# A change to a kernel

A Trainium2 kernel in raw Bass. Each change is traced through the code before it is run; then its result is given, and at the end why.

## The inputs

From the reference program:

~~~python
D_MODEL = 1024
BATCH = 1
SEQ = 128
DEPTH = 4
DEC_BATCH = 1
DEC_SEQ = 1024
PAST_LEN = 128
GRID_W = 64
N_MIXERS = 3
D_INNER = D_MODEL
RMS_EPS = 1e-6
RWKV_HEAD = 64
RWKV_HEADS = D_INNER // RWKV_HEAD
DECAY_LORA = 64
ICL_LORA = 64
GN_EPS = 64e-5
HEAD_DIM = 64
N_HEADS = D_INNER // HEAD_DIM
KV_HEADS = 4
Q_PER_KV = N_HEADS // KV_HEADS
ROPE_FREQS = HEAD_DIM // 4
ROPE_BASE = 10000.0
Q_BLOCK = 128
ATTN_IN_COLS = (N_HEADS + 2 * KV_HEADS) * HEAD_DIM + D_INNER
CONV_W = 3
N_LAYERS_A = (DEPTH + 2) // 3
N_LAYERS_B = (DEPTH + 1) // 3
N_LAYERS_C = DEPTH // 3
kernel_name = 'hybrid_rwkv7_gqa_shortconv_diffusion_step'
~~~

The reference program's inputs, by name, type and shape:

~~~text
x_prompt: float32 [1, 128, 1024]
x_sample: float32 [1, 1024, 1024]
state_rwkv: float32 [1, 2, 2, 16, 64, 64]
cache_k: float32 [1, 1, 128, 4, 64]
cache_v: float32 [1, 1, 128, 4, 64]
c: float32 [1, 1024]
c_ctx: float32 [1024]
norm_pre: float32 [4, 1024]
norm_post: float32 [4, 1024]
w_ada: float32 [4, 1024, 3072]
b_ada: float32 [4, 3072]
rwkv_mu: float32 [2, 6, 1024]
rwkv_w_in: float32 [2, 4, 1024, 1024]
rwkv_decay0: float32 [2, 2, 1024]
rwkv_decay1: float32 [2, 2, 1024, 64]
rwkv_decay2: float32 [2, 2, 64, 1024]
rwkv_icl0: float32 [2, 2, 1024]
rwkv_icl1: float32 [2, 2, 1024, 64]
rwkv_icl2: float32 [2, 2, 64, 1024]
rwkv_k_k: float32 [2, 1024]
rwkv_k_a: float32 [2, 1024]
rwkv_r_k: float32 [2, 16, 64]
rwkv_gn_w: float32 [2, 1024]
rwkv_gn_b: float32 [2, 1024]
rwkv_w_out: float32 [2, 1024, 1024]
attn_w_in: float32 [1, 1024, 2560]
attn_q_norm: float32 [1, 64]
attn_k_norm: float32 [1, 64]
attn_w_out: float32 [1, 1024, 1024]
conv_w_in: float32 [1, 1024, 4096]
conv_w: float32 [1, 3, 1024]
conv_b: float32 [1, 1024]
conv_w_out: float32 [1, 1024, 1024]
~~~

## The kernel

This version passes the check below. Parts that the changes do not touch are left out, as marked.

~~~python
from contextlib import ExitStack
import math
import numpy as np
import concourse.bass as bass
from concourse import mybir
from concourse.alu_op_type import AluOpType as ALU
ACT = mybir.ActivationFunctionType
F32 = mybir.dt.float32
F32R = mybir.dt.float32r
P = 128
D = 1024
NB = D // P
# ... lines 13 to 19 left out
HD = 64
# ... lines 21 to 23 left out
WSLOTS = 2
# ... lines 25 to 29 left out
def build(nc, io, layers=(0, 1, 2, 3)):
    g = Core()
    g.io = io
# ... lines 33 to 44 left out
        g.slab, g.slab_r = sb_both("w_slab", [P, WSLOTS, NB * P])
# ... lines 46 to 48 left out
        g.stage, g.stage_r = sb_both("stage", [P, 2, T])
        g.ones = sb("ones", [P, P])
        g.ident = sb("ident", [P, P])
# ... lines 52 to 57 left out
        g.ps = ctx.enter_context(nc.psum_tensor("ps", [P, 8, 512], F32))
        n = NB * T
        g.big = [g.arena[:, i * n:(i + 1) * n].rearrange("p (b t) -> p b t", b=NB) for i in range(4)]
# ... lines 61 to 110 left out
    io = g.io
# ... lines 112 to 121 left out
        rows = [g.arena[:, at + i * 512:at + (i + 1) * 512] for i in range(2)]
# ... lines 123 to 127 left out
        block = ctx.enter_context(nc.Block())
        @block.sync
        def _(sp):
            sp.dma_start(cond, io["cond"]).then_inc(cond_ok, 16)
            sp.dma_start(g.ident[:, :], io["ident"]).then_inc(ident_in, 16)
            def group(i):
                for t in range(ADA_TILES):
                    s = ADA_TILES * (i % 2) + t
                    sp.dma_start(wa[s], io["w_ada"][ADA_TILES * i + t]).then_inc(wa_in[i % 2], 16)
            group(0)
            group(1)
            sp.dma_start(g.chan[:, :], io["chan"]).then_inc(loaded, 16)
            sp.dma_start(g.x[:, :, :], io["x"]).then_inc(loaded, 16)
            sp.dma_start(g.ones[:, :], io["ones"]).then_inc(loaded, 16)
            sp.dma_start(g.head_ones[:, :], io["head_ones"]).then_inc(loaded, 16)
            for i in range(2, ADA_GROUPS):
                sp.wait_ge(rows_mm, i - 1)
                group(i)
            sp.wait_ge(loaded, 64)
        @block.scalar
        def _(act):
            act.wait_ge(cond_ok, 16)
            nc.scalar.activation(sig, cond, ACT.Sigmoid).then_inc(sig_ok, 1)
            act.wait_ge(set_ok, 4)
            for i in range(ADA_GROUPS):
                act.wait_ge(rows_mm, i + 1)
                if i >= 2:
                    act.wait_ge(cols_mm, i - 1)
                for t in range(ADA_TILES):
                    at_ = 32 * t
                    nc.scalar.copy(rows[i % 2][at_:at_ + 2, :], g.ps[at_:at_ + 2, i % 2, :]).then_inc(rows_sb, 1)
# ... lines 159 to 219 left out
def phase_prenorm(nc, g, layer):
# ... lines 221 to 225 left out
    with ExitStack() as ctx:
# ... lines 227 to 229 left out
        block = ctx.enter_context(nc.Block())
        if MIXER[layer] == 0 and layer:
            @block.sync
            def _(sp):
                sp.dma_start(g.x_kept[1], g.x[:, :, :]).then_inc(x_st, 16)
                sp.wait_ge(x_st, 16)
        @block.scalar
        def _(act):
            for b in range(NB):
                if b >= 2:
                    act.wait_ge(sq_used, b - 1)
                nc.scalar.activation(sq[b % 2], g.x[:, b, :], ACT.Square).then_inc(sq_ok, 1)
            act.wait_ge(ms_ok, 1)
            nc.scalar.activation(root, ms, ACT.Ln).then_inc(root_ok, 1)
            act.wait_ge(root_ok, 1)
            nc.scalar.activation(rstd, root, ACT.Exp, scale=-0.5).then_inc(rstd_ok, 1)
            for b in range(NB):
                act.wait_ge(tmp_ok, b + 1)
                for c, a0, a1 in token_ranges():
                    nc.scalar.activation(h[:, b, a0:a1], tmp[:, b, a0:a1], ACT.Identity, bias=ada[:, b, c:c + 1],
                                         scale=ada[:, 8 + b, c:c + 1]).then_inc(h_ok, 1)
            act.wait_ge(h_ok, 2 * NB)
        @block.tensor
        def _(pe):
            norm_matmuls(pe, g, sq, sq_ok, sq_used, 0)
        @block.vector
        def _(dve):
            dve.wait_ge(sq_used, NB)
            nc.vector.tensor_scalar(as3(ms), slot_view(g.ps[:, 0:3, :]), 1.0 / D, RMS_EPS, ALU.mult, ALU.add).then_inc(ms_ok, 1)
            dve.wait_ge(rstd_ok, 1)
            for b in range(NB):
                nc.vector.tensor_tensor(tmp[:, b, :], g.x[:, b, :], rstd, op=ALU.mult).then_inc(tmp_ok, 1)
            dve.wait_ge(tmp_ok, NB)
def load_slabs(sp, g, first, count, slab_in, proj_done, n0=0):
    def one(n, s, free=True):
        if free:
            sp.wait_ge(proj_done, n - WSLOTS + 1)
        src = g.io["w"][bass.ds(first - n0 + n, 1)].rearrange("o p k -> (o p) k")
        sp.dma_start(g.slab[:, s, :], src).then_inc(slab_in[s], 16)
# ... lines 269 to 279 left out
    while n < end:
        one(n, n % WSLOTS)
        n += 1
def multiply(pe, g, rhs, slot, bank, done):
    for k in range(NB):
        for c in range(CH):
            mm = pe.matmul(g.ps[:, bank + c, 0:CW], g.slab[:, slot, k * P:(k + 1) * P], rhs[:, k, c * CW:(c + 1) * CW],
                           start=k == 0, stop=k == NB - 1)
# ... lines 288 to 303 stand in the diff
        dve.wait_ge(rows_high_ok, k + 1)
        nc.vector.tensor_tensor(g.big_r[low][:, k, :], g.big[low][:, k, :], g.big_r[high][:, k, :], op=ALU.subtract).then_inc(rows_ok, 1)
def multiply_split(pe, g, high, low, slot, bank, done, rows_ok=None):
    w_high, w_low = g.stage_r[:, slot, 0:D], g.slab_r[:, slot]
# ... lines 308 to 316 left out
def project(pe, g, rhs, count, n0, slab_in, evacuated, proj_done, split=None):
    def one(n, u):
# ... lines 319 to 322 left out
        else:
            pe.wait_ge(slab_in[s], 16 * (n // WSLOTS + 1) if isinstance(n, int) else (n - s) * (16 // WSLOTS) + 16)
# ... lines 325 to 346 left out
W_RWKV = 34
# ... lines 348 to 355 left out
def strided(ap, off, *dims, rows=slice(0, P)):
    base = ap[rows]
    return bass.AP(base.tensor, base.offset + off, [list(base.ap[0])] + [list(d) for d in dims])
RWKV_MATS = (("decay", 4, 1), ("rate", 5, 1), ("key", 1, NB), ("receptance", 0, NB), ("value", 2, NB), ("gate", 3, NB))
def phase_rwkv_project(nc, g, layer, j):
# ... lines 361 to 369 left out
    back = [[g.big[1][:, 3 * i + k, :] for k in range(3)] for i in range(2)]
    prod = [kk[1], g.big[0][:, 0, :]]
    half_mu, rest_mu = [g.stage[:, i, D:D + 48] for i in range(2)]
    bonus = [g.big[0][:, 1 + i, :] for i in range(2)]
# ... lines 374 to 379 stand in the diff
    rates_in = dict(zip([*range(RCP + 2, RCP + 7), VAL + 1, VAL + 2, VAL + 3, VAL + 5], range(NB + 1)))
    rates_in.update({GATE + b: NB + b + 1 for b in range(NB - 1)})
# ... lines 382 to 394 left out
    with ExitStack() as ctx:
        sem = Sems(nc, ctx)
        mu_ok, edge_ok, pre_ok, half_ok, xx_ok, lora_xs_ok, xs_ok, hi_ok, lo_ok, high_ok, low_ok = sem(
            "mu_ok", "edge_ok", "pre_ok", "half_ok", "xx_ok", "lora_xs_ok", "xs_ok", "hi_ok", "lo_ok", "high_ok", "low_ok")
        proj_done, rows_free, norm_mm, rate_mm, sum_mm = sem("proj_done", "rows_free", "norm_mm", "rate_mm", "sum_mm")
        copied, sq_ok, root_ok, inv_ok, rate_ok, sig_ok = sem("copied", "sq_ok", "root_ok", "inv_ok", "rate_ok", "sig_ok")
        max_ok, kk_ok, rk_ok, asum_ok, t_ok, p_ok, silu_ok, bonus_ok, up_in, turn_ok = sem(
            "max_ok", "kk_ok", "rk_ok", "asum_ok", "t_ok", "p_ok", "silu_ok", "bonus_ok", "up_in", "turn_ok")
        slab_in, stored, rate_st, kk_st, silu_st, bonus_st, kr_in, v_in = [
            [sem(f"{n}{i}") for i in range(2)]
            for n in ("slab_in", "stored", "rate_stored", "kk_stored", "silu_stored", "bonus_stored", "kr_in", "v_in")]
        block = ctx.enter_context(nc.Block())
        blocks = lambda b, arr: g.scan_in[b::NB, arr].rearrange("t p n -> p t n")
        tiled = lambda ap: ap.rearrange("p (t n) -> p t n", n=P)
# ... lines 409 to 417 stand in the diff
            def load_kr(b):
                sp.wait_ge(stored[b % 2], 16 * (5 + b // 2))
                if b >= 2:
                    sp.wait_ge(p_ok, b - 1)
                else:
                    sp.wait_ge(xs_ok, 3 * NB + 3 * b + 2)
                for k, arr in enumerate((A_K, A_R)):
                    sp.dma_start(tiled(back[b % 2][k]), blocks(b, arr)).then_inc(kr_in[b % 2], 16)
            def load_v(b):
                sp.wait_ge(stored[b % 2], 16 * (9 + b // 2))
                if b >= 2:
                    sp.wait_ge(bonus_ok, CH * (b - 1))
                else:
                    sp.wait_ge(xs_ok, 3 * NB + 3 * b + 3)
                sp.dma_start(tiled(back[b % 2][2]), blocks(b, A_V)).then_inc(v_in[b % 2], 16)
# ... lines 433 to 438 left out
            slab(0)
# ... lines 440 to 455 stand in the diff
                        load_kr(b + 1)
                    store_gate(b - 1)
                    if b + 1 < NB:
                        load_v(b + 1)
# ... lines 460 to 467 left out
        def _(pe):
            def lora_down(n):
                pe.wait_ge(slab_in[n], 16)
# ... lines 471 to 478 left out
            def first_keys():
                pe.wait_ge(slab_in[0], 32)
                pe.wait_ge(copied, 1)
                for k in range(NB):
                    pe.wait_ge(xs_ok, k + 1)
# ... lines 484 to 489 left out
            def slab(n, m, between):
                s = n % 2
                pe.wait_ge(low_ok, n - 2)
                if n > GATE + 1:
                    pe.wait_ge(silu_ok, n - GATE - 1)
# ... lines 495 to 537 left out
            def sums(b, c):
# ... lines 539 to 541 left out
                pe.matmul(g.ps[:, bank(("sum", b, c)), 0:CW], g.head_ones[:, :], prod[b % 2][:, chunk(c)], start=True, stop=True).then_inc(sum_mm, 1)
# ... lines 543 to 562 left out
        def _(act):
            def high_rows(m, k):
                act.wait_ge(xs_ok, NB * (m - 2) + k + 1)
                A.copy(high[:, k, :], low[:, k, :]).then_inc(hi_ok, 1)
            def copy_out(n):
# ... lines 568 to 573 left out
                if KEY + 2 <= n < RCP + 2:
                    act.wait_ge(kk_ok, n - KEY - 1)
                A.copy(as3(e), slot_view(g.ps[:, 3 * (n % 2):3 * (n % 2) + 3, :])).then_inc(copied, 1)
# ... lines 577 to 607 left out
            def high_slab_of(n):
                act.wait_ge(slab_in[n % 2], 16 * (n // 2 + 1))
                act.wait_ge(proj_done, n - 1)
                A.copy(g.stage_r[:, n % 2, 0:D], g.slab[:, n % 2]).then_inc(turn_ok, 1)
# ... lines 612 to 631 left out
            A.copy(strided(xx[:, 0, :], 0, (T, NB), (CTX, 2)), strided(h[:, 0, :], 1, (T, NB), (CTX, 2))).then_inc(edge_ok, 1)
            A.copy(strided(xx[:, 0, :], CTX - 1, (T, NB), (LAT, 2)), strided(h[:, 0, :], CTX - 2, (T, NB), (LAT, 2))).then_inc(edge_ok, 1)
# ... lines 634 to 645 left out
            A.copy(as3(lora[1]), slot_view(g.ps[:, 3:6, :])).then_inc(copied, 1)
# ... lines 647 to 673 left out
            high_slab_of(GATE + 1)
            for b in range(NB):
                if b < NB - 1:
                    for c in range(CH):
                        rates(NB + b + 1, c)
# ... lines 679 to 693 stand in the diff
                if n >= W_RWKV:
# ... lines 695 to 701 stand in the diff
                dve.wait_ge(pre_ok, NB * m + k + 1)
                V.scalar_tensor_tensor(out, xx[:, k, :], half_mu[:, 8 * r + k:8 * r + k + 1], out, op0=ALU.mult, op1=ALU.add).then_inc(ok, 1)
            def rows_of(m, k):
                if k < NB - 1:
                    dve.wait_ge(rows_free, (NB - 1) * (m - 1) + k + 1)
                else:
                    dve.wait_ge(proj_done, first[m])
                V.scalar_tensor_tensor(low[:, k, :], xx[:, k, :], ch(g, "mu", 48 * j + 8 * RWKV_MATS[m][1] + k), h[:, k, :],
                                       op0=ALU.mult, op1=ALU.add).then_inc(xs_ok, 1)
            def low_rows(m, k):
                dve.wait_ge(hi_ok, NB * (m - 2) + k + 1)
                V.tensor_tensor(low_r[:, k, :], low[:, k, :], high[:, k, :], op=ALU.subtract).then_inc(lo_ok, 1)
# ... lines 714 to 718 left out
            def unit_keys(b):
                dve.wait_ge(inv_ok, b + 1)
# ... lines 721 to 726 stand in the diff
                for k in range(2, NB):
                    rows_of(m, k)
# ... lines 729 to 734 stand in the diff
                V.scalar_tensor_tensor(rb, rb, ch(g, "r_k", 8 * j + b), kb, op0=ALU.mult, op1=ALU.mult).then_inc(rk_ok, 1)
# ... lines 736 to 756 left out
                V.tensor_tensor(bonus[b % 2][:, chunk(c)], g.ps[:, bank(("sum", b, c)), 0:CW], back[b % 2][2][:, chunk(c)],
                                op=ALU.mult).then_inc(bonus_ok, 1)
# ... lines 759 to 773 left out
            for b in range(NB):
                if b < NB - 1:
                    dve.wait_ge(rows_free, NB - 1 + b + 1)
                else:
                    dve.wait_ge(proj_done, KEY + 1)
                low_rows(2, b)
            for n in range(KEY, W_RWKV):
# ... lines 781 to 817 left out
                if m == 2 and 1 <= b <= 4:
                    for i in (2 * b - 2, 2 * b - 1):
                        V.scalar_tensor_tensor(xx[:, i, :], xx[:, i, :], 0.5, h[:, i, :], op0=ALU.mult, op1=ALU.subtract).then_inc(xx_ok, 1)
# ... lines 821 to 827 left out
PAIRS = NT * NB // 2
CTX_PAIRS = NB // 2
HALVES = (slice(0, HD), slice(HD, P))
# ... lines 831 to 839 left out
def phase_scan(nc, g, j):
    io = g.io
# ... lines 842 to 849 left out
    reset, gram_mask, level_mask, pair_mask, y1, w_all = [const[:, lay[n]:] for n in ("reset", "gram", "level", "pair", "y1", "w")]
    bits = lambda ap: ap.bitcast(mybir.dt.uint32)
    raw = [take(5 * 512) for _ in range(2)]
# ... lines 853 to 859 left out
    xt = [take(512) for _ in range(2)]
# ... lines 861 to 867 left out
    ps = g.ps[:, :, :].rearrange("p b n -> p (b n)")
    ALL = slice(0, P)
    V, A = nc.vector, nc.scalar
    U8 = [(d, s) for d in range(2) for s in range(2)]
    tau = lambda d, step: step if d == 0 else 1 - step
    lx = lambda d, p, s: d * 256 + p * P + s * HD
    wk = lambda k: w_all[:, (k - 1) * 512:]
# ... lines 875 to 877 left out
    with ExitStack() as ctx:
# ... lines 879 to 881 left out
        gram_mm, init_mm, u_mm, x_mm, t_mm, rhs_mm, sa_mm, st_mm, y_mm, tok_mm, rv_mm = sem(
            "gram_mm", "init_mm", "u_mm", "x_mm", "t_mm", "rhs_mm", "sa_mm", "st_mm", "y_mm", "tok_mm", "rv_mm")
        g_ok, y1_ok, xa_ok, t1_ok, xt_ok, w_ok, rhs_ok, saa_ok, sav_ok, sum_ok, sm_ok, y_ok, tok_ok, tokv_ok, rv_ok = sem(
# ... lines 885 to 887 left out
        block = ctx.enter_context(nc.Block())
# ... lines 889 to 943 left out
        def _(pe):
            def gram(q, t):
# ... lines 946 to 952 left out
                else:
                    pe.wait_ge(y1_ok, 2 * q + 1)
                for u in range(4):
                    for h in range(2):
                        mm = pe.matmul(strided(ps, (3 + h) * 512 + u * P, (1, P)),
                                       strided(bk[q % 2], u * 256 + t * P, (1, P), rows=HALVES[h]),
                                       strided(ar[q % 4], u * 256 + t * P, (1, P), rows=HALVES[h]), start=True, stop=True)
                        if u == 3:
                            mm.then_inc(gram_mm, 1)
            def inverse_start(q):
                pe.wait_ge(y1_ok, 2 * q + 2)
                if q:
                    pe.wait_ge(w_ok, 10 * q)
# ... lines 966 to 973 stand in the diff
                    pe.wait_ge(xt_ok, 5 * q)
                for h in range(2):
                    for p in range(2):
                        mm = pe.matmul(strided(ps, (1 + p) * 512, (1, 256), rows=HALVES[h]), g.ident[HALVES[p], HALVES[p]],
                                       strided(y1, h * 256, (1, 256), rows=HALVES[p]), start=True, stop=True)
# ... lines 979 to 985 stand in the diff
                    for h in range(2):
                        for p in range(2):
# ... lines 988 to 1018 stand in the diff
                pe.wait_ge(g_ok, 4 * q + 4)
                pe.wait_ge(y1_ok, 2 * q + 2)
                if q:
                    pe.wait_ge(sum_ok, 2 * q - 2)
                for u in range(4):
                    mm = pe.transpose(strided(ps, 3 * 512 + u * P, (1, P)), strided(vraw[q % 4], u * P, (1, P)), g.ident[:, :])
# ... lines 1025 to 1061 left out
            def chain_sa(c, step):
                pe.wait_ge(rhs_ok, 2 * c + step + 1)
                pe.wait_ge(xt_ok, 5 * c + 5)
# ... lines 1065 to 1098 left out
            for q in range(PAIRS + 1):
                here, chain, nxt = q < PAIRS, q >= 1, q + 1 < PAIRS
                c = q - 1
                if here:
                    inverse_start(q)
                if chain:
                    chain_rhs(c, 0)
                if here:
# ... lines 1107 to 1145 stand in the diff
                act.wait_ge(raw_in[q % 2], 96 * (q // 2 + 1))
                if q == 0:
# ... lines 1148 to 1150 left out
                for s in range(2):
                    b = 2 * slot(q) + s
                    A.activation(strided(kd, s * P, (256, 2), (1, P)), strided(raw[q % 2], 512 + s * P, (256, 2), (1, P)), ACT.Identity,
                                 bias=less[:, b:b + 1], scale=ch(g, "k_a", 8 * j + b)).then_inc(t_ok, 1)
            def exps(q):
# ... lines 1156 to 1159 left out
                for out, src, sign in (
# ... lines 1161 to 1163 left out
                    (er[:, 256:512], d0[:, 256:512], DECAY_SCALE),
                    (fac[q % 4][:, 0:8], strided(cum, HD - 1, (HD, 8)), -DECAY_SCALE),
# ... lines 1166 to 1176 stand in the diff
                    if q >= 2:
                        act.wait_ge(st_mm, 2 * q - 2)
                    for t in range(2):
                        A.copy(sav[q % 2][HALVES[t], t * 512:t * 512 + 512], ps[HALVES[t], 3 * 512:4 * 512]).then_inc(tok_ok, 1)
                else:
                    act.wait_ge(tok_mm, 3 * q + 2)
                    A.copy(tok[q % 2][:, 0:512], ps[:, 4 * 512:5 * 512]).then_inc(tok_ok, 1)
            def copy_values(q):
                act.wait_ge(rv_mm, q + 1)
                if q >= 2:
                    act.wait_ge(rhs_ok, 2 * q - 2)
                A.copy(strided(rv[q % 2], 0, (HD, 2), (P, 4), (1, HD)), strided(ps, 3 * 512, (512, 2), (HD, 4), (1, HD))).then_inc(rv_ok, 1)
# ... lines 1189 to 1196 stand in the diff
                       strided(ps, 5 * 512, (512, 2), (HD, 2), (1, HD), rows=HALVES[1 - step])).then_inc(saa_ok, 1)
            def chain_y(c, step):
# ... lines 1199 to 1201 left out
                A.copy(strided(ys[c % 2], step * HD, (256 + (1 - 2 * step) * HD, 2), (P, 2), (1, HD)),
# ... lines 1203 to 1206 left out
            for q in range(PAIRS + 1):
                here, chain, nxt, nxt2 = q < PAIRS, q >= 1, q + 1 < PAIRS, q + 2 < PAIRS
                c = q - 1
                if here:
                    act.wait_ge(init_mm, 2 * q + 1)
                    A.copy(x, ps[:, 0:512]).then_inc(xa_ok, 1)
                if nxt:
                    exps(q + 1)
                if here:
# ... lines 1216 to 1240 stand in the diff
                if here:
                    copy_t(q, 5)
        @block.vector
        def _(dve):
            def decay(q):
# ... lines 1246 to 1248 left out
                V.tensor_tensor_scan(cum, reset[:, 0:512], raw[q % 2][:, 0:512], 0.0, op0=ALU.mult, op1=ALU.add).then_inc(cum_ok, 1)
            def decay_before(q):
                dve.wait_ge(cum_ok, q + 1)
                V.tensor_tensor(d0, cum, raw[q % 2][:, 0:512], op=ALU.subtract).then_inc(d0_ok, 1)
            def rate(q):
                if q:
                    dve.wait_ge(b_ok, q)
                V.scalar_tensor_tensor(bb, raw[q % 2][:, 2048:2560], -1.0, raw[q % 2][:, 512:1024], op0=ALU.mult, op1=ALU.mult).then_inc(bb_ok, 1)
            def key(q):
                dve.wait_ge(t_ok, 2 * q + 2)
                V.tensor_tensor(kd, kd, raw[q % 2][:, 1536:2048], op=ALU.mult).then_inc(kd_ok, 1)
# ... lines 1260 to 1272 left out
                                strided(ab, P, (256, 4), (HD, 2), (1, HD)), op=ALU.mult).then_inc(k_ok, 1)
            def decayed_r(q):
# ... lines 1275 to 1297 stand in the diff
                                      strided(ps, p * 512, (HD, 2), (n, HD // n), (1, n))).then_inc(w_ok, 1)
            def copy_tokens(q):
# ... lines 1300 to 1308 left out
            def chain_sa(c, step):
                dve.wait_ge(sa_mm, 2 * c + step + 1)
                V.tensor_copy(strided(sav[c % 2], (1 - step) * 512 + 256, (HD, 2), (P, 2), (1, HD), rows=HALVES[step]),
                              strided(ps, 5 * 512 + P, (512, 2), (HD, 2), (1, HD), rows=HALVES[step])).then_inc(sav_ok, 1)
# ... lines 1313 to 1331 left out
            for q in range(2):
# ... lines 1333 to 1336 left out
                if q == 0:
                    decayed_a(q)
                    decayed_b(q)
# ... lines 1340 to 1346 stand in the diff
                here, chain, nxt, nxt2 = q < PAIRS, q >= 1, q + 1 < PAIRS, q + 2 < PAIRS
                c = q - 1
                if here:
                    dve.wait_ge(init_mm, 2 * q + 2)
                    V.tensor_copy(strided(xt[q % 2], 0, (P, 2), (256, 2), (1, P)),
# ... lines 1352 to 1366 left out
                if nxt:
# ... lines 1368 to 1370 left out
                    chain_state(c, 0)
                if here:
# ... lines 1373 to 1386 stand in the diff
                    chain_state(c, 1)
                if nxt:
                    if q + 1 == CTX_PAIRS:
                        dve.wait_ge(init_in, 32)
                if here and q:
# ... lines 1392 to 1398 left out
        def _(pool):
            nc.gpsimd.memset(st_ctx, 0.0).then_inc(zero_ok, 1)
            nc.gpsimd.tensor_scalar(less, ch(g, "k_a", 8 * j, 8), -1.0, 1.0, ALU.mult, ALU.add).then_inc(less_ok, 1)
def phase_rwkv_finish(nc, g, j):
# ... lines 1403 to 1407 left out
    V, A = nc.vector, nc.scalar
    with ExitStack() as ctx:
# ... lines 1410 to 1413 left out
        block = ctx.enter_context(nc.Block())
# ... lines 1415 to 1417 left out
        def _(sp):
            for b in range(NB):
                if b >= 4:
                    sp.wait_ge(out_ok, b - 3)
                yf, yb, bonus, gate = [ap.rearrange("p (t n) -> p t n", n=P) for ap in sets[b % 4]]
                for dst, d in ((yf, 0), (yb, 1)):
                    sp.dma_start(dst, g.scan_y[d, b::NB].rearrange("t p n -> p t n")).then_inc(y_in[b % 4], 16)
                for dst, arr in ((bonus, A_BONUS), (gate, A_G)):
                    sp.dma_start(dst, g.scan_in[b::NB, arr].rearrange("t p n -> p t n")).then_inc(rest_in[b % 4], 16)
# ... lines 1427 to 1453 left out
        def _(act):
            def squares(b):
                for c in range(CH):
                    act.wait_ge(yc_mm, CH * b + c + 1)
                    if b >= 2:
                        act.wait_ge(var_mm, CH * (b - 2) + c + 1)
                    A.activation(sq[b % 2][:, chunk(c)], g.ps[:, y_bank(b, c), 0:CW], ACT.Square).then_inc(sq_ok, 1)
            squares(0)
            squares(1)
            for b in range(NB):
                root = sets[b % 4][1]
                if b >= 2:
                    squares(b)
                for c in range(CH):
                    r = CH * b + c
                    act.wait_ge(var_mm, r + 1)
                    A.activation(root[:, chunk(c)], g.ps[:, var_bank(b, c), 0:CW], ACT.Ln, bias=g.eps[:, 0:1], scale=1.0 / HD).then_inc(ln_ok, 1)
                act.wait_ge(ln_ok, CH * (b + 1))
                A.activation(root, root, ACT.Exp, scale=-0.5).then_inc(inv_ok, 1)
        @block.vector
        def _(dve):
            def finish(b):
                t, root, bonus, gate = sets[b % 4]
                dve.wait_ge(inv_ok, b + 1)
                for c in range(CH):
                    V.scalar_tensor_tensor(t[:, chunk(c)], g.ps[:, y_bank(b, c), 0:CW], ch(g, "gn_w", 8 * j + b), root[:, chunk(c)],
                                           op0=ALU.mult, op1=ALU.mult).then_inc(yn_ok, 1)
                dve.wait_ge(yn_ok, CH * (b + 1))
                dve.wait_ge(rest_in[b % 4], 32 * (b // 4 + 1))
                V.scalar_tensor_tensor(t, t, ch(g, "gn_b", 8 * j + b), bonus, op0=ALU.add, op1=ALU.add).then_inc(sum_ok, 1)
                dve.wait_ge(sum_ok, b + 1)
                V.tensor_tensor(og[:, b, :], t, gate, op=ALU.mult).then_inc(out_ok, 1)
            V.scalar_tensor_tensor(center, g.head_ones[:, :], -1.0 / HD, g.ident[:, :], op0=ALU.mult, op1=ALU.add).then_inc(center_ok, 1)
            for b in range(NB):
                finish(b)
            dve.wait_ge(out_ok, NB)
# ... lines 1490 to 1497 left out
def phase_attention_project(nc, g):
# ... lines 1499 to 1502 left out
    base = w_base("attn")
    V, A = nc.vector, nc.scalar
    QK = NB + 2
    with ExitStack() as ctx:
        sem = Sems(nc, ctx)
        v_in, tab_in, ctx_in, v_mm, v_ok, out_st, proj_done, sq_ok, norm_mm, rot_mm, ms_ok, root_ok, inv_ok, c_ok, s_ok, t_ok, q_ok, sig_ok, silu_ok, qw_ok = sem(
            "v_in", "tab_in", "ctx_in", "v_mm", "v_ok", "out_st", "proj_done", "sq_ok", "norm_mm", "rot_mm", "ms_ok", "root_ok",
            "inv_ok", "c_ok", "s_ok", "t_ok", "q_ok", "sig_ok", "silu_ok", "qw_ok")
        slab_in = [sem(f"slab_in{i}") for i in range(WSLOTS)]
        block = ctx.enter_context(nc.Block())
# ... lines 1513 to 1515 left out
        def _(sp):
            sp.dma_start(wv, g.io["wv"]).then_inc(v_in, 16)
            sp.dma_start(cos, g.io["cos"]).then_inc(tab_in, 16)
            sp.dma_start(sin, g.io["sin"]).then_inc(tab_in, 16)
            sp.dma_start(rot, g.io["rot"]).then_inc(tab_in, 16)
            sp.dma_start(keys[:, :, T:T + P], g.io["ck"]).then_inc(ctx_in, 16)
            sp.dma_start(vals[:, NT, :], g.io["cv"]).then_inc(ctx_in, 16)
            load_slabs(sp, g, base, 18, slab_in, proj_done)
            sp.wait_ge(q_ok, 2 * QK)
            sp.dma_start(g.io["k_out"], keys[:, :, 0:P]).then_inc(out_st, 16)
            sp.wait_ge(v_ok, 1)
            sp.dma_start(g.io["v_out"], vals[:, 0, :]).then_inc(out_st, 16)
            sp.wait_ge(out_st, 32)
            sp.wait_ge(ctx_in, 32)
# ... lines 1530 to 1626 left out
def phase_attention(nc, g):
    q, sg = g.big[1], g.big[2]
    keys, vals, _, _, _ = attn_memory(g)
# ... lines 1630 to 1633 left out
    V, A = nc.vector, nc.scalar
    rows = [slice(0, HD), slice(HD, P)]
    flat = g.ps[:, :, :].rearrange("p a n -> p (a n)")
    score_at = (0, 3 * 512)
    first = [0]
# ... lines 1639 to 1653 left out
    with ExitStack() as ctx:
# ... lines 1655 to 1657 left out
        block = ctx.enter_context(nc.Block())
        @block.tensor
        def _(pe):
# ... lines 1661 to 1689 left out
            def values(n):
                b, t = attention_unit(n)
                kv = b // 4
                pe.wait_ge(tr_ok, first[n + 1])
# ... lines 1694 to 1717 left out
        def _(act):
# ... lines 1719 to 1723 left out
            def turned(n, h, k):
# ... lines 1725 to 1731 left out
                A.copy(prob_t[n % 2][h][:, 3 * k * P:3 * k * P + w], g.ps[:, turned_bank(n, h, k), 0:w]).then_inc(tr_ok, 1)
# ... lines 1733 to 1774 left out
def phase_conv(nc, g):
# ... lines 1776 to 1779 left out
    V, A = nc.vector, nc.scalar
    with ExitStack() as ctx:
        sem = Sems(nc, ctx)
        proj_done, evacuated, c_ok, u_ok, w1_ok, w0_ok, w2_ok, b_ok, sig_ok, silu_ok, out_ok = sem(
            "proj_done", "evacuated", "c_ok", "u_ok", "w1_ok", "w0_ok", "w2_ok", "b_ok", "sig_ok", "silu_ok", "out_ok")
        high_ok, low_ok, rows_high_ok, rows_ok = sem("high_ok", "low_ok", "rows_high_ok", "rows_ok")
        slab_in = [sem(f"slab_in{i}") for i in range(WSLOTS)]
        block = ctx.enter_context(nc.Block())
        @block.sync
        def _(sp):
            load_slabs(sp, g, w_base("conv"), 4 * NB, slab_in, proj_done)
        @block.tensor
        def _(pe):
            def block_of(b, first=False):
                for u in range(4):
                    pe.wait_ge(low_ok, 4 * b + u + 1)
                    if u == 2:
                        pe.wait_ge(c_ok, b + 1)
                    elif u == 3:
                        pe.wait_ge(evacuated, 3 * b + 1)
                    elif not first:
                        pe.wait_ge(evacuated, 3 * b - 1 + u)
                    multiply_split(pe, g, H_HIGH, H_LOW, u % 2, 3 * (u % 2), proj_done, rows_ok if first and u == 0 else None)
            block_of(0, True)
            with pe.Fori(1, NB) as b:
                block_of(b)
        @block.scalar
        def _(act):
            for b in range(NB):
                act.wait_ge(proj_done, 4 * b + 1)
                if b:
                    act.wait_ge(u_ok, b)
                A.copy(as3(cs), slot_view(g.ps[:, 0:3, :])).then_inc(c_ok, 1)
                act.wait_ge(proj_done, 4 * b + 4)
# ... lines 1814 to 1827 stand in the diff
            for b in range(NB):
# ... lines 1829 to 1860 left out
def phase_output(nc, g, layer):
# ... lines 1862 to 1864 left out
    base = (w_base("rwkv", layer // 3) + W_RWKV, w_base("attn") + 18, w_base("conv") + 32)[kind]
# ... lines 1866 to 1872 left out
    V, A = nc.vector, nc.scalar
    with ExitStack() as ctx:
        sem = Sems(nc, ctx)
        proj_done, evacuated, sq_ok, zero_ok, acc_ok, sum_mm, ms_ok, root_ok, rstd_ok, tmp_ok, x_ok = sem(
            "proj_done", "evacuated", "sq_ok", "zero_ok", "acc_ok", "sum_mm", "ms_ok", "root_ok", "rstd_ok", "tmp_ok", "x_ok")
        high_ok, low_ok, rows_high_ok, rows_ok = sem("high_ok", "low_ok", "rows_high_ok", "rows_ok")
        slab_in = [sem(f"slab_in{i}") for i in range(WSLOTS)]
        block = ctx.enter_context(nc.Block())
        @block.sync
        def _(sp):
            load_slabs(sp, g, base, NB, slab_in, proj_done)
        @block.tensor
        def _(pe):
            project(pe, g, og, NB, 0, slab_in, evacuated, proj_done, (tmp_at, og_at, low_ok, rows_ok))
            pe.wait_ge(evacuated, NB)
            pe.wait_ge(acc_ok, NB)
            for c in range(CH):
                mm = pe.matmul(g.ps[:, c, 0:CW], g.ones[:, :], acc[:, c * CW:(c + 1) * CW], start=True, stop=True)
            mm.then_inc(sum_mm, 1)
        @block.scalar
        def _(act):
            for b in range(NB):
                act.wait_ge(proj_done, b + 1)
                A.copy(as3(m[:, b, :]), slot_view(g.ps[:, 3 * (b % 2):3 * (b % 2) + 3, :])).then_inc(evacuated, 1)
                act.wait_ge(evacuated, b + 1)
                if b >= 2:
                    act.wait_ge(acc_ok, b - 1)
                A.activation(sq[b % 2], m[:, b, :], ACT.Square).then_inc(sq_ok, 1)
            act.wait_ge(ms_ok, 1)
# ... lines 1902 to 1920 stand in the diff
                V.tensor_tensor(acc, acc, sq[b % 2], op=ALU.add).then_inc(acc_ok, 1)
            dve.wait_ge(sum_mm, 1)
            V.tensor_scalar(as3(ms), slot_view(g.ps[:, 0:3, :]), 1.0 / D, RMS_EPS, ALU.mult, ALU.add).then_inc(ms_ok, 1)
# ... lines 1924 to 1935 left out
        block = ctx.enter_context(nc.Block())
        @block.sync
        def _(sp):
            sp.dma_start(g.io["y"], g.x[:, :, :]).then_inc(stored, 16)
            sp.wait_ge(stored, 16)
# ... lines 1941 to 1970 left out
    put("y1", np.tile(same, (1, 8)))
# ... lines 1972 to 1998 left out
    io = constants()
# ... lines 2000 to 2031 left out
def program(nc, arrays, **kw):
    io = {k: nc.dram_tensor(f"in_{k}", a.shape, F32, kind="ExternalInput").ap() for k, a in arrays.items()}
    io.update({k: nc.dram_tensor(f"out_{k}", s, F32, kind="ExternalOutput").ap() for k, s in OUTS.items()})
# ... lines 2035 to 2052 left out
~~~

## The check

Each version is built for the chip and then run in the instruction-level simulator with its race detector on. The run must end, and the outputs must be finite and agree with the reference within bounds. A version can fail by a data race, a semaphore race, a deadlock, NaN or inf, wrong values, a read of memory that it has not written, or a refusal by the build. The simulator fills memory that was never written with NaN and refuses most reads of bytes that still belong to an earlier tile.

## Change 1, to the kernel above

~~~diff
--- before.py
+++ after.py
@@ -288,16 +288,13 @@
     mm.then_inc(done, 1)
 def take_high(nc, dst, src):
     return nc.vector.tensor_copy(dst, src)
-def high_slab(nc, g, dve, n, slab_in, proj_done, high_ok):
+def split_slab(nc, g, dve, n, slab_in, proj_done, high_ok, low_ok):
     dve.wait_ge(slab_in[n % WSLOTS], 16 * (n // WSLOTS + 1))
     if n >= WSLOTS:
         dve.wait_ge(proj_done, n - WSLOTS + 1)
     take_high(nc, g.stage_r[:, n % WSLOTS, 0:D], g.slab[:, n % WSLOTS]).then_inc(high_ok, 1)
-def split_slabs(nc, g, pool, count, high_ok, low_ok):
-    with pool.Fori(0, count // WSLOTS) as i:
-        for s in range(WSLOTS):
-            pool.wait_ge(high_ok, WSLOTS * i + s + 1)
-            nc.gpsimd.tensor_tensor(g.slab_r[:, s], g.slab[:, s], g.stage_r[:, s, 0:D], op=ALU.subtract).then_inc(low_ok, 1)
+    dve.wait_ge(high_ok, n + 1)
+    nc.vector.tensor_tensor(g.slab_r[:, n % WSLOTS], g.slab[:, n % WSLOTS], g.stage_r[:, n % WSLOTS, 0:D], op=ALU.subtract).then_inc(low_ok, 1)
 def split_rows(nc, g, dve, high, low, rows_high_ok, rows_ok):
     for k in range(NB):
         take_high(nc, g.big_r[high][:, k, :], g.big[low][:, k, :]).then_inc(rows_high_ok, 1)
@@ -374,6 +371,8 @@
     base = w_base("rwkv", j)
     first = [0, 1, 2, 10, 18, 26]
     KEY, RCP, VAL, GATE = first[2:]
+    raw = lambda n: g.slab[:, n % 2] if n < GATE + 2 else g.big[0][:, 3 + n % 2, 0:D]
+    turned = [first[m] + i for m in (3, 4, 5) for i in range(2)]
     rows = (slice(0, HD), slice(HD, P))
     chunk = lambda c: slice(c * CW, (c + 1) * CW)
     V, A = nc.vector, nc.scalar
@@ -409,9 +408,13 @@
         @block.sync
         def _(sp):
             def slab(n):
-                if n >= WSLOTS:
+                if n >= GATE + 4:
+                    sp.wait_ge(low_ok, n - WSLOTS - KEY)
+                elif n >= GATE + 2:
+                    sp.wait_ge(xs_ok, 3 * NB + 4 + n % 2)
+                elif n >= WSLOTS:
                     sp.wait_ge(proj_done, n - WSLOTS + 1)
-                sp.dma_start(g.slab[:, n % WSLOTS, :], g.io["w"][base + n]).then_inc(slab_in[n % WSLOTS], 16)
+                sp.dma_start(raw(n), g.io["w"][base + n]).then_inc(slab_in[n % WSLOTS], 16)
             def store_kk(b):
                 sp.wait_ge(kk_ok, b + 1)
                 sp.dma_start(blocks(b, A_KK), tiled(kk[b % 2])).then_inc(kk_st[b % 2], 16)
@@ -440,16 +443,20 @@
             slab(1)
             sp.dma_start(up, g.io["lora_up"][j]).then_inc(up_in, 16)
             for n in range(1, W_RWKV):
-                if n + 1 < W_RWKV and n >= 1:
+                if n <= GATE:
                     slab(n + 1)
+                elif n + 2 < W_RWKV:
+                    slab(n + 2)
                 if KEY + 2 <= n < RCP:
                     store_kk(n - KEY - 2)
                 elif RCP < n <= RCP + 2:
                     store_kk(n - RCP + NB - 3)
                 if n == GATE:
-                    for b in range(2):
-                        load_kr(b)
-                        load_v(b)
+                    load_kr(0)
+                    load_v(0)
+                    slab(GATE + 2)
+                    load_kr(1)
+                    load_v(1)
                 elif n > GATE:
                     b = n - GATE
                     if b + 1 < NB:
@@ -679,15 +686,6 @@
                 gate(b)
             for s in range(2):
                 act.wait_ge(rate_st[s], 16 * 16)
-        @block.gpsimd
-        def _(pool):
-            for n in range(KEY + 1, W_RWKV):
-                turned = [first[m] + i for m in (3, 4, 5) for i in range(2)]
-                if n in turned:
-                    pool.wait_ge(turn_ok, turned.index(n) + 1)
-                else:
-                    pool.wait_ge(high_ok, n - KEY - sum(t < n for t in turned))
-                nc.gpsimd.tensor_tensor(g.slab_r[:, n % 2], g.slab[:, n % 2], g.stage_r[:, n % 2, 0:D], op=ALU.subtract).then_inc(low_ok, 1)
         @block.vector
         def _(dve):
             def high_slab_of(n):
@@ -695,7 +693,14 @@
                     return
                 dve.wait_ge(slab_in[n % 2], 16 * (n // 2 + 1))
                 dve.wait_ge(proj_done, n - 1)
-                V.tensor_copy(g.stage_r[:, n % 2, 0:D], g.slab[:, n % 2]).then_inc(high_ok, 1)
+                V.tensor_copy(g.stage_r[:, n % 2, 0:D], raw(n)).then_inc(high_ok, 1)
+                dve.wait_ge(high_ok, n - KEY - sum(t < n for t in turned))
+                low_slab(n)
+            def low_slab(n):
+                V.tensor_tensor(g.slab_r[:, n % 2], raw(n), g.stage_r[:, n % 2, 0:D], op=ALU.subtract).then_inc(low_ok, 1)
+            def turned_low(n):
+                dve.wait_ge(turn_ok, turned.index(n) + 1)
+                low_slab(n)
             def from_scaled(m, k, ok):
                 r = RWKV_MATS[m][1]
                 out = (lora_xs[0], lora_xs[1], low)[m][:, k, :]
@@ -721,6 +726,7 @@
                 dve.wait_ge(copied, KEY + b + 1)
                 V.scalar_tensor_tensor(kk[b % 2], evac[b % 2], ch(g, "k_k", 8 * j + b), kk[b % 2], op0=ALU.mult, op1=ALU.mult).then_inc(kk_ok, 1)
             def transition(m, extra):
+                turned_low(first[m])
                 rows_of(m, 0)
                 rows_of(m, 1)
                 low_rows(m, 0)
@@ -729,6 +735,7 @@
                     low_rows(m, k - 1)
                     extra(k)
                 low_rows(m, NB - 1)
+                turned_low(first[m] + 1)
             def weighted_keys(b):
                 dve.wait_ge(kr_in[b % 2], 32 * (b // 2 + 1))
                 kb, rb, _ = back[b % 2]
@@ -966,8 +973,8 @@
                 for h in range(2):
                     for u in range(4):
                         for p in range(2):
-                            off = h * 256 + u * HD
-                            mm = pe.matmul(strided(ps, off, (1, HD), rows=HALVES[p]), strided(y1, off, (1, HD), rows=HALVES[p]),
+                            mm = pe.matmul(strided(ps, u * P + h * HD, (1, HD), rows=HALVES[p]),
+                                           strided(y1, h * 256 + u * HD, (1, HD), rows=HALVES[p]),
                                            g.ident[HALVES[p], HALVES[p]], start=True, stop=True)
                 mm.then_inc(init_mm, 1)
                 if q:
@@ -979,7 +986,7 @@
                 mm.then_inc(init_mm, 1)
             def level_u(q, k):
                 n = 1 << k
-                pe.wait_ge(xa_ok, 9 * q + 2 * k - 1)
+                pe.wait_ge(xa_ok, 5 * q + k)
                 if k == 1:
                     pe.wait_ge(t1_ok, q + 1)
                 for d, s in U8:
@@ -988,31 +995,36 @@
                             u = 2 * d + s
                             mm = pe.matmul(strided(ps, p * 512 + u * 32, (1, 32), rows=HALVES[h]),
                                            strided(gr[q % 3], (1 - p) * 1024 + h * 512 + u * P, (1, HD), rows=HALVES[p]),
-                                           strided(x, h * 256 + u * HD + d * n, (2 * n, 32 // n), (1, n), rows=HALVES[p]), start=True, stop=True)
+                                           strided(x, u * P + h * HD + d * n, (2 * n, 32 // n), (1, n), rows=HALVES[p]), start=True, stop=True)
                 mm.then_inc(u_mm, 1)
             def level_x(q, k):
-                n = 1 << k
                 pe.wait_ge(w_ok, 10 * q + 2 * k)
                 if k > 1:
                     pe.wait_ge(xt_ok, 5 * q + k - 1)
                 for d, s in U8:
                     for h in range(2):
                         for p in range(2):
-                            mm = pe.matmul(strided(ps, h * 512 + (2 * d + s) * 32, (1, 32), rows=HALVES[p]),
+                            mm = pe.matmul(strided(ps, h * 512 + (2 * d + s) * HD, (1, HD), rows=HALVES[p]),
                                            strided(xt[q % 2], lx(d, p, s), (1, HD), rows=HALVES[h]),
-                                           strided(wk(k), lx(d, p, s) + d * n, (2 * n, 32 // n), (1, n), rows=HALVES[h]), start=True, stop=True)
+                                           strided(wk(k), lx(d, p, s), (1, HD), rows=HALVES[h]), start=True, stop=True)
                 mm.then_inc(x_mm, 1)
             def level_t(q, k):
-                n = 1 << k
-                if k == 5:
-                    pe.wait_ge(w_ok, 10 * q + 10)
-                    pe.wait_ge(xt_ok, 5 * q + 4)
+                pe.wait_ge(xa_ok, 5 * q + k + 1)
+                if k > 1:
+                    pe.wait_ge(xt_ok, 5 * q + k - 1)
+                for d, s in U8:
+                    mm = pe.transpose(strided(ps, 2 * 512 + lx(d, 0, s), (P, 2), (1, HD)), strided(x, (2 * d + s) * P, (1, P)), g.ident[:, :])
+                mm.then_inc(t_mm, 1)
+            def last_level_t(q):
+                k, n = 5, 32
+                pe.wait_ge(w_ok, 10 * q + 10)
+                pe.wait_ge(xt_ok, 5 * q + 4)
                 for d, s in U8:
                     for p in range(2):
                         for h in range(2):
                             mm = pe.matmul(strided(ps, 2 * 512 + d * P + p * HD + s * 32, (1, 32), rows=HALVES[h]),
                                            strided(wk(k), lx(d, p, s), (1, HD), rows=HALVES[h]),
-                                           strided(xt[q % 2], lx(d, p, s) + (1 - d) * n, (2 * n, 32 // n), (1, n), rows=HALVES[h]), start=True, stop=True)
+                                           strided(xt[q % 2], lx(d, p, s) + (1 - d) * n, (1, n), rows=HALVES[h]), start=True, stop=True)
                 mm.then_inc(t_mm, 1)
             def tokens(q):
                 pe.wait_ge(v_in[q % 4], 32 * (q // 4 + 1))
@@ -1107,39 +1119,40 @@
                     level_u(q, 1)
                     tokens(q)
                     level_x(q, 1)
-                    level_t(q, 1)
                 if chain:
                     chain_sa(c, 0)
                 if here:
                     level_u(q, 2)
+                    level_t(q, 1)
                     values(q)
                     level_x(q, 2)
-                    level_t(q, 2)
                 if chain:
                     chain_state(c, 0)
                 if here:
                     level_u(q, 3)
+                    level_t(q, 2)
                 if nxt:
                     gram(q + 1, 0)
                 if here:
                     level_x(q, 3)
-                    level_t(q, 3)
                 if chain:
                     chain_rhs(c, 1)
                 if here:
                     level_u(q, 4)
+                    level_t(q, 3)
                 if nxt:
                     gram(q + 1, 1)
+                if here:
+                    level_x(q, 4)
                 if chain:
                     chain_sa(c, 1)
                 if here:
-                    level_x(q, 4)
+                    level_u(q, 5)
                     level_t(q, 4)
-                    level_u(q, 5)
                 if chain:
                     chain_state(c, 1)
                 if here:
-                    level_t(q, 5)
+                    last_level_t(q)
         @block.scalar
         def _(act):
             def keys(q):
@@ -1166,11 +1179,8 @@
                 ):
                     A.activation(out, src, ACT.Exp, scale=sign).then_inc(exp_ok, 1)
             def copy_x(q, k):
-                n = 1 << k
                 act.wait_ge(x_mm, 4 * q + k)
-                for h in range(2):
-                    A.copy(strided(x, 256 * h, (P + n, 2), (2 * n, HD // n), (1, n)),
-                           strided(ps, 512 * h, (HD, 2), (n, HD // n), (1, n))).then_inc(xa_ok, 1)
+                A.copy(strided(x, 0, (HD, 2), (P, 4), (1, HD)), strided(ps, 0, (512, 2), (HD, 4), (1, HD))).then_inc(xa_ok, 1)
             def copy_tokens(q, part):
                 if part == 0:
                     act.wait_ge(tok_mm, 3 * q + 1)
@@ -1189,8 +1199,11 @@
             def copy_t(q, k):
                 n = 1 << k
                 act.wait_ge(t_mm, 5 * q + k)
-                A.copy(strided(xt[q % 2], n, (256 - n, 2), (2 * n, P // n), (1, n)),
-                       strided(ps, 2 * 512, (P, 2), (n, P // n), (1, n))).then_inc(xt_ok, 1)
+                if k < 5:
+                    src = strided(ps, 2 * 512 + n, (256 - n, 2), (2 * n, P // n), (1, n))
+                else:
+                    src = strided(ps, 2 * 512, (P, 2), (n, P // n), (1, n))
+                A.copy(strided(xt[q % 2], n, (256 - n, 2), (2 * n, P // n), (1, n)), src).then_inc(xt_ok, 1)
             def chain_sa(c, step):
                 act.wait_ge(sa_mm, 2 * c + step + 1)
                 A.copy(strided(sav[c % 2], step * 512, (HD, 2), (P, 2), (1, HD), rows=HALVES[1 - step]),
@@ -1216,25 +1229,25 @@
                     copy_tokens(q, 0)
                     copy_tokens(q, 1)
                     copy_x(q, 1)
-                    copy_t(q, 1)
                 if chain:
                     chain_sa(c, 0)
                 if here:
+                    copy_t(q, 1)
                     copy_values(q)
                 if nxt2:
                     keys(q + 2)
                 if here:
                     copy_x(q, 2)
-                    copy_t(q, 2)
                 if chain:
                     chain_y(c, 0)
                 if here:
+                    copy_t(q, 2)
                     copy_x(q, 3)
                     copy_t(q, 3)
+                    copy_x(q, 4)
                 if chain:
                     chain_sa(c, 1)
                 if here:
-                    copy_x(q, 4)
                     copy_t(q, 4)
                 if chain:
                     chain_y(c, 1)
@@ -1275,23 +1288,26 @@
                 dve.wait_ge(exp_ok, 5 * q + 4)
                 V.tensor_tensor(strided(ar[q % 4], HD, (P, 8), (1, HD)), strided(raw[q % 2], 1024, (HD, 8), (1, HD)),
                                 strided(er, 0, (HD, 8), (1, HD)), op=ALU.mult).then_inc(r_ok, 1)
+            def pairs(q, t):
+                p = HALVES[1 - t]
+                if q and t == 0:
+                    dve.wait_ge(init_mm, 2 * q)
+                V.copy_predicated(strided(y1, 0, (256, 2), (HD, 4), (1, HD), rows=p),
+                                  bits(strided(pair_mask, 0, (0, 2), (HD, 4), (1, HD), rows=p)),
+                                  strided(ps, 3 * 512, (512, 2), (P, 4), (1, HD), rows=p)).then_inc(y1_ok, 1)
             def masked(q, t):
                 for h in range(2):
                     dve.wait_ge(gram_mm, 4 * q + 2 * t + h + 1)
                     V.tensor_tensor(strided(gr[q % 3], t * 1024 + h * 512, (256, 2), (P, 2), (1, P)),
                                     strided(ps, (3 + h) * 512, (256, 2), (P, 2), (1, P)),
                                     strided(gram_mask, 0, (P, 2), (0, 2), (1, P)), op=ALU.mult).then_inc(g_ok, 1)
-                p = HALVES[1 - t]
-                if q and t == 0:
-                    dve.wait_ge(init_mm, 2 * q)
-                V.copy_predicated(strided(y1, 0, (256, 2), (HD, 4), (1, HD), rows=p),
-                                  bits(strided(pair_mask, 0, (0, 2), (HD, 4), (1, HD), rows=p)),
-                                  strided(ps, 3 * 512, (512, 2), (P, 4), (1, HD), rows=p)).then_inc(y1_ok, 1)
             def level_w(q, k):
                 n = 1 << k
                 dve.wait_ge(u_mm, 5 * q + k)
-                if q:
-                    dve.wait_ge(t_mm, 5 * q - 5 + k)
+                if q and k < 5:
+                    dve.wait_ge(x_mm, 4 * q - 4 + k)
+                elif q:
+                    dve.wait_ge(t_mm, 5 * q)
                 for p in range(2):
                     V.copy_predicated(strided(wk(k), p * P, (256 + n, 2), (2 * n, HD // n), (1, n)),
                                       bits(strided(level_mask, (k - 1) * P, (HD, 2), (n, HD // n), (1, n))),
@@ -1340,7 +1356,9 @@
                     decayed_k(q)
                     decayed_r(q)
                     masked(q, 0)
+                    pairs(q, 0)
                     masked(q, 1)
+                    pairs(q, 1)
             dve.wait_ge(zero_ok, 1)
             chain_start(0)
             for q in range(PAIRS + 1):
@@ -1373,14 +1391,17 @@
                     level_w(q, 3)
                 if nxt:
                     masked(q + 1, 0)
+                    pairs(q + 1, 0)
                 if chain:
                     chain_rhs(c, 1)
                 if here:
                     level_w(q, 4)
+                if nxt:
+                    masked(q + 1, 1)
                 if chain:
                     chain_sa(c, 1)
                 if nxt:
-                    masked(q + 1, 1)
+                    pairs(q + 1, 1)
                 if here:
                     level_w(q, 5)
                 if chain:
@@ -1814,14 +1835,11 @@
                 if b:
                     act.wait_ge(silu_ok, b)
                 A.activation(as3(sig), slot_view(g.ps[:, 3:6, :]), ACT.Sigmoid).then_inc(sig_ok, 1)
-        @block.gpsimd
-        def _(pool):
-            split_slabs(nc, g, pool, 4 * NB, high_ok, low_ok)
         @block.vector
         def _(dve):
             def next_slab(n):
                 if n < 4 * NB:
-                    high_slab(nc, g, dve, n, slab_in, proj_done, high_ok)
+                    split_slab(nc, g, dve, n, slab_in, proj_done, high_ok, low_ok)
             next_slab(0)
             split_rows(nc, g, dve, H_HIGH, H_LOW, rows_high_ok, rows_ok)
             next_slab(1)
@@ -1902,19 +1920,16 @@
             A.activation(root, ms, ACT.Ln).then_inc(root_ok, 1)
             act.wait_ge(root_ok, 1)
             A.activation(rstd, root, ACT.Exp, scale=-0.5).then_inc(rstd_ok, 1)
-        @block.gpsimd
-        def _(pool):
-            split_slabs(nc, g, pool, NB, high_ok, low_ok)
         @block.vector
         def _(dve):
-            high_slab(nc, g, dve, 0, slab_in, proj_done, high_ok)
+            split_slab(nc, g, dve, 0, slab_in, proj_done, high_ok, low_ok)
             split_rows(nc, g, dve, tmp_at, og_at, rows_high_ok, rows_ok)
-            high_slab(nc, g, dve, 1, slab_in, proj_done, high_ok)
+            split_slab(nc, g, dve, 1, slab_in, proj_done, high_ok, low_ok)
             V.memset(acc, 0.0).then_inc(zero_ok, 1)
             dve.wait_ge(zero_ok, 1)
             for b in range(NB):
                 if b + 2 < NB:
-                    high_slab(nc, g, dve, b + 2, slab_in, proj_done, high_ok)
+                    split_slab(nc, g, dve, b + 2, slab_in, proj_done, high_ok, low_ok)
                 dve.wait_ge(sq_ok, b + 1)
                 if b:
                     dve.wait_ge(acc_ok, b)
~~~

### Trace

1. The diff, hunk by hunk.
- `split_slab`: replaces `high_slab` and the Pool `split_slabs`. DVE now makes stage_r and slab_r; `high_ok`, `low_ok`.
- rwkv constants: `raw(n)` is g.slab below GATE+2, else big[0] block 3 + n%2. `turned` moves here.
- SP `slab(n)`: three waits (low_ok, xs_ok, proj_done), destination `raw(n)`, still `slab_in[n % 2]`.
- SP loop: `slab(n + 1)` up to GATE, `slab(GATE + 2)` inside n == GATE, then `slab(n + 2)`.
- Pool block removed. DVE gains `low_slab`, `turned_low` and two calls in `transition`.
- Scan PE: x re-laid as u*P + h*HD; xa_ok now 5 per q; full 64-wide level_x in banks 0/1; level_t is a transpose into bank 2 for k < 5; last_level_t keeps k = 5.
- Scan ACT: one full `copy_x`, new `copy_t` source. New orders on PE and ACT.
- Scan DVE: `pairs` split from `masked`; level_w waits x_mm for k < 5.
- conv and output: Pool blocks removed, `split_slab` called.

2. `split_slab` counts. For n = 0, slab_in[0] ≥ 16, high_ok → 1, wait high_ok ≥ 1, low_ok → 1. For n = 2, proj_done ≥ 1 covers slot 0's last PE read. For n = 7 in the output phase, proj_done ≥ 6 and high_ok ≥ 8. The same-engine read after write is closed by `dve.wait_ge(high_ok, n + 1)`. Both inputs are SBUF at partition 0 with fp32r output, as Pool had. The refill in `load_slabs` waits on proj_done n - 1, which follows PE's wait on low_ok. Clean.

3. Constants: KEY = 2, RCP = 10, VAL = 18, GATE = 26, W_RWKV = 34, turned = 10, 11, 18, 19, 26, 27. low_ok reaches n - KEY after slab n, which matches PE's `low_ok, n - 2`. For n = 3 the high_ok wait is 1. For n = 12 it is 12-2-2 = 8: slabs 3..9 give 7 and slab 12 the eighth. Good.

4. Does `turned_low` stall DVE for ever? `turned_low(26)` needs ACT's `high_slab_of(26)`, which waits proj_done 25. `turned_low(27)` follows rows_of(5, 7), which already waits proj_done 26. Pieces of the ACT order are left out, but no printed line closes a cycle.

5. Who else owns big[0] blocks 3 and 4? xs_ok gets 8 increments per m for m = 2..5, so m = 5 covers 25..32. `load_kr` and `load_v` use the same arithmetic for big[1]. slab(28) waits xs_ok ≥ 24+4+0 = 28, so row 3 has been read; slab(29) waits ≥ 29, so row 4 has. prod and bonus hold blocks 0..2. The definitions of xx and h are left out, but the counts fit the last use of each row.

6. Refills from 30 up: slab(30) waits low_ok ≥ 30-2-2 = 26, which is low of slab 28, so slab 28 has landed and both DVE reads are over. slab(33) waits 29, low of slab 31. Those loads also keep one DMA at a time on each slab_in semaphore.

7. Is that also true of slab(28)? slab_in[0] is shared with slab 26. xs_ok ≥ 28 comes after `turned_low(first[m])` at the head of transition(5), which waited turn_ok 5, which ACT gave only after slab_in[0] ≥ 16*14. So slab 26 had landed. Ordered.

8. Is it true of slab(29)? slab_in[1] is shared with slab 27. SP at n = 26 issues slab(27) after proj_done ≥ 26, then load_kr(0) (xs_ok 26), load_v(0) (27), slab(28) (28), load_kr(1) (29), load_v(1) (30). At n = 27 it issues slab(29), on `sp.wait_ge(xs_ok, 3 * NB + 4 + n % 2)`, value 29. None of these SP waits is on slab_in, and the stored counts they name belong to key, receptance and value blocks.

9. Does xs_ok 30 imply that slab 27 arrived? In DVE order: turned_low(26), rows 0, 1, low 0, rows 2, low 1, rows 3, low 2, rows 4 (29), low 3, rows 5 (30), ..., rows 7 (32), low 6, low 7, and only then `turned_low(first[m] + 1)`. The chain to 30 uses rows_free, hi_ok up to 28 and turn_ok 5. hi_ok comes from ACT's high_rows. ACT's reader of slab 27 is `high_slab_of(GATE + 1)`, printed directly before the final rates/gate loop; the high rows of m = 5 must come before that loop as far as its printed calls show. So hi_ok 28 does not follow ACT's wait for slab 27.

10. Run it. rows_of(5, 0..6) wait only on rows_free from project 25, so xs_ok can be near 30 when proj_done becomes 26. SP then issues slab(27), the two back loads, slab(28), two more and slab(29) with little or no waiting. Slabs 27 and 29 are both in flight on slab_in[1]. ACT waits slab_in[1] ≥ 16*14 = 224, with 208 from the thirteen earlier loads. Some of slab 29's 16 increments can supply part of the missing 16, and the wait may pass before slab 27 has landed. The Trainium skill's DMA page says exactly that two DMAs in flight sharing one semaphore let the later one's engine completions fill the count, and that DMAs from one issuing engine do not complete in order. Before the change, slab(29) waited proj_done 28, which followed project 27 and so slab 27's arrival. That cover is gone.

11. Scan counts. xa_ok: init gives 5q+1, copy_x(k) gives 5q+k+1. level_u(k) waits 5q+k, and level_t(k) waits 5q+k+1. xt_ok stays 5 per q. copy_t(k) waits t_mm, issued after level_x(k), so xt is not overwritten early. x is overwritten by copy_x(k+1) after x_mm, which follows level_t(k) in PE order. level_w(k < 5) waits x_mm 4(q-1)+k, the last reader of wk(k). The k = 5 reader is last_level_t, t_mm 5q. Closed.

12. Scan orders and banks. Bank 2 is rewritten by level_t(1) after t1_ok, which level_u(1) already waited for, and by level_t(k) after xt_ok 5q+k-1. Cells of level_x (banks 0/1, 256 columns) are copied before level_u(k+1) through xa_ok. `pairs(q+1, 1)` reads banks 3 and 4 later, but tokens and inverse_start wait y1_ok 2q+2. PE's x4, sa, u5, t4 fits ACT's copy_x(4), chain_sa, copy_t(4) and DVE's masked, chain_sa, pairs, level_w(5). No cycle. The constant w_all outside the level columns is left out, so the values there cannot be fully settled.

13. Ranking. The slab_in[1] overlap of slabs 27 and 29 comes in the first RWKV layer, before any scan, and rests on an ordering that is absent on every schedule. It is a wait that different increments can meet. A stale read of slab 27 could accompany it, but the semaphore is the first object at fault. The forecast is a semaphore race.

Verdict before the run: it fails with a semaphore race (chance of passing: 15 in 100).

### Result

The version failed with a semaphore race.

~~~text
SemaphoreRace: Activation (I-3911) waits for semaphore $133 slab_in1_3 >= 224, which can be met by SP (I-626) (incremented it to 224) and also by SP (I-644) (incremented it to 240): on hardware the wait may pass after either.
~~~

## Trying a fix

Steps 8 to 10 found it. Activation's wait is `high_slab_of(27)`: $133, `slab_in1_3`, at 16*14 = 224. The SP instruction reaching 224 is slab 27's load; the one reaching 240 is slab 29's. Slab 29's load needs an order after slab 27's arrival, which `slab(n)` can take from the shared semaphore itself.

~~~diff
--- before.py
+++ after.py
@@ -413,4 +413,5 @@
                 elif n >= GATE + 2:
                     sp.wait_ge(xs_ok, 3 * NB + 4 + n % 2)
+                    sp.wait_ge(slab_in[n % 2], 16 * (n // 2))
                 elif n >= WSLOTS:
                     sp.wait_ge(proj_done, n - WSLOTS + 1)
~~~

For n = 29 SP waits for 16*14 = 224, all increments of slabs 1 to 27 on that semaphore, so 240 follows what Activation counted. For n = 28 the same formula covers slabs 0 to 26. Only loads SP has already issued are needed, so no cycle arises. Slabs 30 to 33 remain ordered by `low_ok`. The main risk is a second fault in the scan, whose relaid cells and left-out lines the failed run may not have reached. Chance of passing: 77 in 100.

The patched version passed the check.

The run confirms that SP's wait for 224 before slab 29 removes the race, and it showed no scan fault; the patched version was not run on a chip. The patch cures the fault. It gives up the overlap of slabs 27 and 29, and SP's later commands also stand behind that wait. For slab 28 the wait adds no needed order, since step 7 already had it.

## Why change 1 failed

The deciding rule comes from the Trainium skill's DMA page: a wait on a semaphore shared by two DMAs in flight can pass on increments of the later one. An increment that the wait does not count is safe once it is ordered after the wait, or after the increments that the wait counts. Before the change, `proj_done` 28 gave the first order: it followed the use of slab 27, hence ACT's wait. For slab 29, the `xs_ok` wait that replaced it frees only the `big[0]` rows.

A chip could be harmed too (not run): early engine completions of slab 29 could fill the count, and ACT could then copy an incomplete slab 27.

The trace in hindsight. The forecast was right. Steps 8 to 10 decided it, and they hold; the message adds 240, the count after slab 29, which the trace did not state. Step 7 holds for slab 28.

Step 9 partly rested on left-out ACT lines for where the high rows of m = 5 stand relative to `high_slab_of(GATE + 1)`; the result bears out its conclusion. Steps 4, 5 and 12 also leaned on unprinted lines. The pass of the patched version settles their open doubts about a cycle, the `big[0]` rows and the `w_all` constants as far as the check goes. The runs showed no second fault.

To carry over. When a DMA load is moved to a new buffer and its old buffer-free wait is replaced, check that the new wait also proves that the previous load on the same semaphore has landed or has been waited for, separately for each slot, because a wait that frees the destination need not do so.
